# A change to a kernel

A Trainium2 kernel in raw Bass. Each change is traced through the code before it is run; then its result is given, and at the end why.

## The inputs

From the reference program:

~~~python
D_MODEL = 1024
BATCH = 1
SEQ = 256
DEPTH = 2
GRID_W = 64
CTX_LEN = 256
N_MIXERS = 2
NORM_EPS = 1e-6
N_MOD = 6
SSD_D_INNER = 2 * D_MODEL
SSD_HEAD_DIM = 64
SSD_N_HEADS = SSD_D_INNER // SSD_HEAD_DIM
SSD_N_GROUPS = 4
SSD_D_STATE = 128
SSD_CONV = 5
SSD_CHUNK = 128
SSD_CONV_DIM = SSD_D_INNER + 2 * SSD_N_GROUPS * SSD_D_STATE
SSD_IN_DIM = SSD_D_INNER + SSD_CONV_DIM + 2 * SSD_N_HEADS
ATT_HEAD_DIM = 64
ATT_Q_HEADS = D_MODEL // ATT_HEAD_DIM
ATT_KV_HEADS = 4
ATT_GROUP = ATT_Q_HEADS // ATT_KV_HEADS
ATT_Q_BLOCK = 128
ATT_SCALE = ATT_HEAD_DIM ** -0.5
ROPE_THETA = 10000.0
ATT_QKV_DIM = (ATT_Q_HEADS + 2 * ATT_KV_HEADS) * ATT_HEAD_DIM
MOE_GROUPS = 4
MOE_EXPERTS_PER_GROUP = 8
MOE_EXPERTS = MOE_GROUPS * MOE_EXPERTS_PER_GROUP
MOE_TOP_K = 2
MOE_D_FF = D_MODEL // 2
MOE_ROW_BLOCK = 256
N_SSD_LAYERS = (DEPTH + 1) // 2
N_ATT_LAYERS = DEPTH // 2
kernel_name = "hybrid_ssd_gqa_hmoe_dit"
~~~

The reference program's inputs, by name, type and shape:

~~~text
x: float32 [1, 256, 1024]
c: float32 [1, 1024]
ctx: float32 [1, 256, 1024]
c_ctx: float32 [1024]
mod_w: float32 [2, 1024, 6144]
mod_b: float32 [2, 6144]
norm1_g: float32 [2, 1024]
norm2_g: float32 [2, 1024]
ssd_w_in: float32 [1, 1024, 5184]
ssd_conv_w: float32 [1, 5, 3072]
ssd_conv_b: float32 [1, 3072]
ssd_dt_bias: float32 [1, 2, 32]
ssd_a_log: float32 [1, 2, 32]
ssd_d: float32 [1, 32]
ssd_norm_g: float32 [1, 2048]
ssd_w_out: float32 [1, 2048, 1024]
att_w_qkv: float32 [1, 1024, 1536]
att_q_gain: float32 [1, 64]
att_k_gain: float32 [1, 64]
att_w_o: float32 [1, 1024, 1024]
moe_w_group: float32 [2, 1024, 4]
moe_b_group: float32 [2, 4]
moe_w_router: float32 [2, 1024, 32]
moe_b_router: float32 [2, 32]
moe_w_gate: float32 [2, 32, 1024, 512]
moe_w_up: float32 [2, 32, 1024, 512]
moe_w_down: float32 [2, 32, 512, 1024]
~~~

## The kernel

This version passes the check below. Parts that the changes do not touch are left out, as marked.

~~~python
from contextlib import ExitStack
import numpy as np
import concourse.bass as bass
from concourse import mybir
ALU = mybir.AluOpType
ACT = mybir.ActivationFunctionType
AX = mybir.AxisListType.X
F32 = mybir.dt.float32
I32 = mybir.dt.int32
U32 = mybir.dt.uint32
P = 128
D = 1024
# ... lines 13 to 22 left out
MODG = NMOD * D // MODC
DI = 2048
HEADS, HD, GROUPS, NS = 32, 64, 4, 128
HG = HEADS // GROUPS
TAPS = 5
XBC = DI + 2 * GROUPS * NS
NCH = XBC // P
# ... lines 30 to 33 left out
C_ID, C_LE, C_GT, C_GE, C_LT, C_ONE, C_IOTA = (i * P for i in range(7))
# ... lines 35 to 42 left out
C_N = C_FOLD + 64
# ... lines 44 to 46 left out
def consts_array():
# ... lines 48 to 54 left out
    half, row = np.divmod(np.arange(P)[:, None], BR)
# ... lines 56 to 66 left out
def hybrid_block(nc, a, out):
    ctx = ExitStack()
    with ctx:
# ... lines 70 to 81 left out
        A_XROW, A_AT, A_BCT, A_Y, A_H, A_WORK = A0, A0 + 8192, A0 + 12288, A0 + 18432, A0 + 26624, A0 + 30720
        ring_at = [0, SLOT, 2 * SLOT, A0, A0 + SLOT, A0 + 2 * SLOT]
        consts = sb("consts", [P, C_N])
# ... lines 85 to 91 left out
        ident = consts[:, C_ID:C_ID + P]
        psum = [ctx.enter_context(nc.psum_tensor(f"bank{i}", [P, COLS], F32)) for i in range(8)]
        mod_dram = dram("mod_dram", [2, 2, NMOD * D])
        f_dram = dram("f_dram", [NT * P, D])
        ac_dram = dram("ac_dram", [2, NT, GROUPS, HG * P])
# ... lines 97 to 104 left out
        U_EARLY = {unit: n for n, unit in enumerate(early)}
# ... lines 106 to 151 left out
        def moe_unit(j):
# ... lines 153 to 156 left out
            b, r = divmod(j - 2, 3)
# ... lines 158 to 164 left out
        def unit_source(n):
            if n < U_Z:
                kind, m = early[n]
                if kind == "mod":
                    l, r = divmod(m, MODU)
# ... lines 170 to 176 left out
            if n < U_MOE[0]:
                half, part = divmod(n - U_WOUT, 2)
# ... lines 179 to 210 left out
        def bc(v, axis, n):
            v = v.unsqueeze(axis)
            return v.to_broadcast([n if i == axis else m for i, m in enumerate(v.shape)])
# ... lines 214 to 219 left out
        NG = 2 * MODG
# ... lines 221 to 226 left out
        def mod_pe(pe, units):
            for q in units:
                g, u = divmod(q, 4)
# ... lines 230 to 247 left out
        def mod_dve(dve, units):
            for q in units:
                g, u = divmod(q, 4)
# ... lines 251 to 257 left out
        def mod_bias_pool(pool, g):
            l, c = divmod(g, MODG)
# ... lines 260 to 262 left out
        def mod_pool(pool):
            for g in range(NG):
                pool.wait_ge(mod_ev, g + 1)
                if g + 2 < NG:
                    mod_bias_pool(pool, g + 2)
                l, c = divmod(g, MODG)
# ... lines 269 to 273 left out
        def mod_wait(eng, groups):
            eng.wait_ge(mod_st[0], 32 * ((groups + 1) // 2))
            eng.wait_ge(mod_st[1], 32 * (groups // 2))
# ... lines 277 to 290 left out
        def norm1_pool(pool, l):
# ... lines 292 to 295 left out
            if l:
                mod_wait(pool, MODG + 1)
# ... lines 298 to 318 left out
        def norm1_act(act, l):
            act.wait_ge(n1_A, 2 * l + 2)
            for i in range(0, 8, 2):
                s, kp = divmod(i, 4)
                act.wait_ge(n1_tp, 8 * l + i + 1)
                for kk in range(2):
                    k = 2 * kp + kk
                    ev = nc.scalar.activation(aT[l][:, k, s * SEQ:(s + 1) * SEQ], psum[N1B[i % 6]][:, kk * SEQ:(kk + 1) * SEQ],
                                              ACT.Identity, bias=modcol[:, s, 0, k:k + 1], scale=modcol[:, s, 2, k:k + 1])
# ... lines 328 to 335 left out
        def norm1_dve(dve, l):
            dve.wait_ge(n1_cols, 16 + 48 * l)
            if l == 0:
                dve.wait_ge(n1_mc, 1)
                mc = psum[6][:, 0:4 * KD].rearrange("p (k w s) -> p w s k", w=2, s=2)
                nc.vector.scalar_tensor_tensor(modcol[:, :, 2, :], mc[:, 1], 1.0, bc(gcol[:, :], 1, 2),
# ... lines 342 to 348 left out
            for i in range(1, 8, 2):
                s, kp = divmod(i, 4)
# ... lines 351 to 356 left out
        def norm1_pe(pe, l):
            if l:
                pe.wait_ge(moe_out, 1)
            for i in range(8):
                s, kp = divmod(i, 4)
                pe.wait_ge(n1_xn, NT * l + 2 * s + 2)
                if i == 6 and l == 0:
                    mod_pe(pe, range(MOD_FIRST))
                    mod_cols_pe(pe)
                if i >= 6:
                    pe.wait_ge((n1_ea, n1_ed)[i % 2], 4 * l + (i - 6) // 2 + 1)
                for kk in range(2):
                    for t in range(2):
                        c = kk * SEQ + t * P
                        tp = nc.tensor.transpose(psum[N1B[i % 6]][:, c:c + P], xn[l][:, 2 * s + t, 2 * kp + kk::KD],
                                                 ident)
                tp.then_inc(n1_tp, 1)
        def mod_cols_pe(pe):
            pe.wait_ge(mod_ev, 1)
            for k in range(KD):
                for half in range(2):
                    mm = nc.tensor.matmul(psum[6][64 * half:64 * half + 64, 4 * k:4 * k + 4], lhsT=mrow[:, 0, k::KD],
                                          rhs=consts[:, C_PICK + 4 * half:C_PICK + 4 * half + 4], start=True, stop=True,
                                          skip_group_check=True)
            mm.then_inc(n1_mc, 1)
        xrow = region(A_XROW, 8192, "p (g t c) -> p g t c", g=GROUPS, t=NT)
        BT = region(A_BCT, 2048, "p (g n) -> p g n", g=GROUPS)
        CT = region(A_BCT + 2048, 2048, "p (g n) -> p g n", g=GROUPS)
        Brow = region(A_BCT + 4096, 2048, "p (t g n) -> p t g n", t=NT, g=GROUPS)
        PADW = SEQ + TAPS - 1
        cin = region(A_WORK, 4 * PADW, "p (b s n) -> p b s n", b=2, s=2)
        cacc = region(A_WORK + 1040, 1024, "p (b n) -> p b n", b=2)
        cxT = region(A_WORK + 2064, 1024, "p (b n) -> p b n", b=2)
        convw = region(A_WORK + 3088, NCH * TAPS, "p (c j) -> p c j", c=NCH)
        convb = region(A_WORK + 3208, NCH)
        wdt = region(A_Y + 3072, KD * 64, "p (k n) -> p k n", k=KD)
        sw_in = sem("sw_in")
        cv_pad = sem("cv_pad")
        cv_in = sem("cv_in")
        cv_out = sem("cv_out")
        cv_silu = sem("cv_silu")
        cv_tp = sem("cv_tp")
        cv_row = sem("cv_row")
        DECAYS_AT = 3
        NROW = 20
        def conv_pe(pe):
            def transposes(c):
                pe.wait_ge(cv_silu, c + 1)
                if c >= 2:
                    pe.wait_ge(cv_row, c - 1)
                for t in range(NT):
                    src = cxT[:, c % 2, t * P:(t + 1) * P] if c < 16 else BT[:, c - 16, t * P:(t + 1) * P]
                    tp = nc.tensor.transpose(psum[4 + c % 2][:, t * P:(t + 1) * P], src, ident)
                tp.then_inc(cv_tp, 1)
            pe.wait_ge(n1_ea, 4)
            pe.wait_ge(n1_ed, 4)
            dt_pe(pe)
            for c in range(NCH):
                if c == DECAYS_AT:
                    decay_pe(pe)
                if c % 4 == 0:
                    unit_wait(pe, U_EARLY["xbc", c // 4])
                w = unit(U_EARLY["xbc", c // 4])
                if c >= 2:
                    pe.wait_ge(cv_in, c - 1)
                for k in range(KD):
                    mm = nc.tensor.matmul(psum[c % 2][:, :], lhsT=w[:, k, (c % 4) * P:(c % 4 + 1) * P],
                                          rhs=aT[0][:, k, :], start=(k == 0), stop=(k == KD - 1))
                    if c == 0 and k == 3:
                        dt_sum_pe(pe)
# ... lines 427 to 432 stand in the diff
            for c in range(NCH + 3):
                if c == DECAYS_AT:
                    decay_act(act)
                if c == DECAYS_AT + 1:
                    for d in range(2):
# ... lines 438 to 443 stand in the diff
                        act.wait_ge(cv_out, c - 1)
                    nc.scalar.activation(cin[:, c % 2, :, 2:2 + SEQ], psum[c % 2][:, :].rearrange(
                        "p (s n) -> p s n", s=2), ACT.Copy).then_inc(cv_in, 1)
                if 1 <= c < NCH + 1:
                    d = c - 1
                    act.wait_ge(cv_out, d + 1)
                    if 2 <= d < 16:
                        act.wait_ge(cv_tp, d - 1)
                    to = cxT[:, d % 2, :] if d < 16 else BT[:, d - 16, :] if d < 20 else CT[:, d - 20, :]
                    nc.scalar.activation(to, cacc[:, d % 2, :], ACT.Silu, bias=convb[:, d:d + 1]).then_inc(cv_silu, 1)
                if 3 <= c < NROW + 3:
                    d = c - 3
                    act.wait_ge(cv_tp, d + 1)
                    to = xrow[:, d // 4, :, d % 4 * P:(d % 4 + 1) * P] if d < 16 else Brow[:, :, d - 16, :]
                    nc.scalar.activation(to, psum[4 + d % 2][:, :].rearrange("p (t n) -> p t n", t=NT),
                                         ACT.Copy).then_inc(cv_row, 1)
        def conv_dve(dve):
            for b in range(2):
                nc.vector.memset(cin[:, b, :, :], 0.0).then_inc(cv_pad, 1)
            dve.wait_ge(sw_in, 16 * 5)
# ... lines 464 to 469 stand in the diff
                acc = cacc[:, c % 2, :].rearrange("p (s n) -> p s n", s=2)
                link(dve, nc.vector.tensor_scalar(acc, cin[:, c % 2, :, 0:SEQ], convw[:, c, 0:1], None, ALU.mult))
                for j in range(1, TAPS):
                    st = nc.vector.scalar_tensor_tensor(acc, cin[:, c % 2, :, j:j + SEQ], convw[:, c, j:j + 1], acc,
                                                        ALU.mult, ALU.add)
                    if j < TAPS - 1:
                        link(dve, st)
                st.then_inc(cv_out, 1)
                mod_dve(dve, mod_after(c))
        dtT = A_WORK + 6144
        dt = region(dtT, 256, "p (t d h) -> p t d h", t=NT, d=2)
        dtA = region(dtT + 256, 256, "p (d t h) -> p d t h", t=NT, d=2)
        acol = region(A_Y + 7168, 256, "p (d t h) -> p d t h", t=NT, d=2)
        acT = region(A_Y + 7424, 256, "p (d n) -> p d n", d=2)
        EX = region(dtT + 512, 768, "p (d t w h) -> p d t w h", d=2, t=NT, w=3)
        wend = region(dtT + 1280, 256, "p (d t h) -> p d t h", d=2, t=NT)
        tmp6 = [region(A_WORK + 4096 + 256 * i, 256) for i in range(6)]
        dtb = region(A_WORK + 5632, 64)
        alog = region(A_WORK + 5696, 64)
        nega = region(A_WORK + 5760, 64)
        dtrow = region(A_Y + 2048, 512)
        dt_mm = sem("dt_mm")
        dt_T = sem("dt_T")
        dt_x = sem("dt_x")
        dt_u = sem("dt_u")
        dt_w = sem("dt_w")
        dt_l = sem("dt_l")
        dt_A = sem("dt_A")
        ex_mm = sem("ex_mm")
        ex_ev = sem("ex_ev")
        ex_ac = sem("ex_ac")
        ac_st = sem("ac_st")
        wend_ok = sem("wend_ok")
        def dt_pe(pe):
            pe.wait_ge(sw_in, 16 * 5)
            for k in range(4):
                for j in range(2):
                    mm = nc.tensor.matmul(psum[6][64 * j:64 * j + 64, :], lhsT=wdt[:, 4 * j + k, :],
                                          rhs=aT[0][:, 4 * j + k, :], start=(k == 0), stop=(k == 3), skip_group_check=True)
            mm.then_inc(dt_mm, 1)
        def dt_sum_pe(pe):
            pe.wait_ge(dt_T, 1)
            for t in range(NT):
                mm = nc.tensor.matmul(psum[7][:, t * 64:(t + 1) * 64], lhsT=dtrow[:, t * P:(t + 1) * P],
                                      rhs=consts[:, C_FOLD:C_FOLD + 64], start=True, stop=True)
            mm.then_inc(dt_mm, 1)
        def dt_dve(dve):
            x, r, w, m, u, lg = tmp6
            dve.wait_ge(dt_mm, 2)
            link(dve, nc.vector.tensor_tensor(x.rearrange("p (t n) -> p t n", t=NT),
                                              psum[7][:, 0:256].rearrange("p (t n) -> p t n", t=NT),
                                              bc(dtb, 1, NT), ALU.add))
            nc.vector.tensor_scalar(r, x, 0.0, None, ALU.max)
            nc.vector.scalar_tensor_tensor(w, x, -1.0, x, ALU.mult, ALU.max).then_inc(dt_x, 1)
            dve.wait_ge(dt_u, 2)
            link(dve, nc.vector.tensor_scalar(w, u, 1.0, None, ALU.add))
            nc.vector.tensor_scalar(m, w, 1.0, None, ALU.is_equal).then_inc(dt_w, 1)
            dve.wait_ge(dt_w, 1)
            dve.wait_ge(dt_l, 1)
            link(dve, nc.vector.scalar_tensor_tensor(w, w, -1.0, m, ALU.add, ALU.add))
            link(dve, nc.vector.reciprocal(w, w))
            link(dve, nc.vector.tensor_tensor(w, w, lg, ALU.mult))
            link(dve, nc.vector.tensor_tensor(w, w, m, ALU.add))
            link(dve, nc.vector.tensor_tensor(w, w, u, ALU.mult))
            dtf = dt.rearrange("p t d h -> p (t d h)")
            link(dve, nc.vector.tensor_tensor(dtf, w, r, ALU.add))
            link(dve, nc.vector.tensor_scalar(nega, nega, -1.0, None, ALU.mult))
            nc.vector.tensor_tensor(dtA.rearrange("p d t h -> p t d h"), dt,
                                    bc(nega.rearrange("p (d h) -> p d h", d=2), 1, NT), ALU.mult).then_inc(dt_A, 1)
        def decay_dve(dve):
            for d in range(2):
                dve.wait_ge(ex_ev, d + 1)
                rows = psum[7][:, 0:384].rearrange("p (t w h) -> p t w h", t=NT, w=3)
                nc.vector.tensor_copy(acol[:, d], rows[:, :, 0, :])
# ... lines 544 to 546 left out
        def dt_act(act):
            x, r, w, m, u, lg = tmp6
            act.wait_ge(dt_mm, 1)
            nc.scalar.activation(dtrow, psum[6][:, :], ACT.Copy).then_inc(dt_T, 1)
            act.wait_ge(sw_in, 16 * 5)
            nc.scalar.activation(nega, alog, ACT.Exp).then_inc(dt_u, 1)
            act.wait_ge(dt_x, 1)
            nc.scalar.activation(u, w, ACT.Exp, scale=-1.0).then_inc(dt_u, 1)
            act.wait_ge(dt_w, 1)
            nc.scalar.activation(lg, w, ACT.Ln).then_inc(dt_l, 1)
        def decay_act(act):
            for d in range(2):
                act.wait_ge(ex_mm, d + 1)
                nc.scalar.activation(EX[:, d].rearrange("p t w h -> p (t w h)"), psum[7][:, 0:384],
                                     ACT.Exp).then_inc(ex_ev, 1)
        def decay_pe(pe):
            pe.wait_ge(dt_A, 1)
            for d in range(2):
                if d:
                    pe.wait_ge(ex_ac, 1)
                upto, after = ((C_LE, C_GT), (C_GE, C_LT))[d]
                for t in range(NT):
                    for w, c in enumerate((upto, after, C_ONE)):
                        at = (t * 3 + w) * HEADS
                        mm = nc.tensor.matmul(psum[7][:, at:at + HEADS], lhsT=consts[:, c:c + P],
                                              rhs=dtA[:, d, t, :], start=True, stop=True)
                mm = nc.tensor.matmul(psum[7][:, 384:512], lhsT=dtA[:, d].rearrange("p t h -> p (t h)"),
                                      rhs=consts[:, upto:upto + P], start=True, stop=True)
                mm.then_inc(ex_mm, 1)
        y = region(A_WORK, 4096, "p (b t n) -> p b t n", b=2, t=NT)
        xdt = region(A_WORK + 4096, 1024, "p (b r n) -> p b r n", b=2, r=HG)
        xw = region(A_WORK + 5120, 1024, "p (b r n) -> p b r n", b=2, r=HG)
        ytmp = region(A_WORK + 7680, COLS)
        zs = region(A_Y, 1024, "p (b n) -> p b n", b=2)
        xd = region(A_Y + 1024, 1024, "p (b r n) -> p b r n", b=2, r=HG)
        acB = region(A_Y + 2048, 2048, "p (b r n) -> p b r n", b=2, r=HG)
        EB = region(A_Y + 4096, 2048, "p (b r n) -> p b r n", b=2, r=HG)
        h = region(A_Y + 6144, 1024, "p (d n) -> p d n", d=2)
        cbm = region(A_Y + 7680, 512, "p (t d n) -> p t d n", t=2, d=2)
# ... lines 586 to 588 left out
        dskip = small(HEADS)
        ngain = small(16)
        gss = small(16, "p (g t) -> p g t", g=GROUPS)
        gms = small(16, "p (g t) -> p g t", g=GROUPS)
        grs = small(16, "p (g t) -> p g t", g=GROUPS)
        STEPS = [(0, 2), (1, 3), (0, 3), (1, 2), (0, 0), (1, 1), (0, 1), (1, 0)]
        FIRST = (0, 1, 4, 5)
        SK, NH = len(STEPS), len(STEPS) - 2
        NI = GROUPS * SK
        ZT = [3, 2, 1, 0]
        GATED = {2: 0, 3: 1, 6: 2, 7: 3}
        sc_in = sem("sc_in")
        sc_ac = [sem(f"sc_ac{i}") for i in range(2)]
        sc_xdt = sem("sc_xdt")
        sc_xw = sem("sc_xw")
        sc_xd = sem("sc_xd")
        sc_cb = sem("sc_cb")
        sc_seg = sem("sc_seg")
        sc_e = sem("sc_e")
        sc_cbm = sem("sc_cbm")
        sc_mix = sem("sc_mix")
        sc_y = sem("sc_y")
        sc_st = sem("sc_st")
        sc_yev = sem("sc_yev")
        sc_h = sem("sc_h")
        fin_in = sem("fin_in")
        z_silu = sem("z_silu")
        z_mul = sem("z_mul")
        gn_ss = sem("gn_ss")
        gn_ms = sem("gn_ms")
        gn_rs = sem("gn_rs")
        gn_y = sem("gn_y")
        gn_tp = sem("gn_tp")
        gn_T = sem("gn_T")
        m1_x = sem("m1_x")
        def heads(v, g):
            return v[:, g * HG:(g + 1) * HG]
        def firsts(i):
            g, k = divmod(i, SK)
            return 4 * g + sum(f < k for f in FIRST)
        def scan_pool(pool):
            pool.wait_ge(wend_ok, 2)
            pool.wait_ge(sc_in, 32)
            for i in range(NI):
                g, k = divmod(i, SK)
                d, t = STEPS[k]
                b = i % 2
                if k == 0:
                    pool.wait_ge(cv_row, 4 * (g + 1))
                x_g = xrow[:, g, t, :].rearrange("p (r n) -> p r n", r=HG)
                if i >= 2:
                    pool.wait_ge(sc_y, i - 1)
                nc.gpsimd.tensor_tensor(xdt[:, b], x_g, bc(heads(dt[:, t, d], g), 2, HD), ALU.mult).then_inc(sc_xdt, 1)
                if k < NH:
                    n = NH * g + k
                    if n >= 2:
                        pool.wait_ge(sc_st, n - 1)
                    nc.gpsimd.tensor_tensor(xw[:, n % 2], x_g, bc(heads(wend[:, d, t], g), 2, HD), ALU.mult).then_inc(
                        sc_xw, 1)
                if k in FIRST:
                    if i >= 4:
                        pool.wait_ge(sc_yev, i - 3)
                    nc.gpsimd.tensor_tensor(xd[:, firsts(i) % 2], x_g, bc(heads(dskip, g), 2, HD), ALU.mult).then_inc(
                        sc_xd, 1)
                if k == 1 and g:
                    grs_pool(pool, g - 1)
            pool.wait_ge(sc_cb, 4 * GROUPS)
            for s in range(2):
                pool.dma_start(gate1[:, s, :], mod_dram[0, s:s + 1, 2 * D:3 * D].to_broadcast([P, D])).then_inc(
                    fin_in, 16)
            grs_pool(pool, GROUPS - 1)
# ... lines 660 to 665 stand in the diff
                if part == 0:
                    if n % NT == 0:
# ... lines 668 to 673 stand in the diff
                    mm = nc.tensor.matmul(psum[n % 2][:, :], lhsT=aT[0][:, k, t * P:(t + 1) * P], rhs=w[:, k, :],
# ... lines 675 to 701 stand in the diff
                    pe.wait_ge(sc_h, NH * g + k - 1)
                    nc.tensor.matmul(psum[6][:, :], lhsT=CT[:, g, t * P:(t + 1) * P], rhs=h[:, d, :],
                                     start=True, stop=True)
                pe.wait_ge(sc_mix, i + 1)
                pe.wait_ge(sc_xdt, i + 1)
                for r in range(HG):
                    mm = nc.tensor.matmul(psum[5][:, r * HD:(r + 1) * HD], lhsT=EB[:, b, r, :], rhs=xdt[:, b, r, :],
                                          start=True, stop=True)
                mm.then_inc(sc_y, 1)
                if k < NH:
                    n = NH * g + k
                    if k == 0:
                        pe.wait_ge(cv_row, 16 + g + 1)
                    pe.wait_ge(sc_xw, n + 1)
                    if n >= 1:
                        pe.wait_ge(sc_h, n)
                    nc.tensor.matmul(psum[7][:, :], lhsT=Brow[:, t, g, :],
                                     rhs=xw[:, n % 2].rearrange("p r n -> p (r n)"), start=True, stop=True).then_inc(
                        sc_st, 1)
                if g and k >= 4:
                    turn(pe, g - 1, k - 4)
        def turn(pe, g, q):
            i = 4 * g + q
            if q == 0:
                pe.wait_ge(gn_y, NT * (g + 1))
            if i >= 2:
                pe.wait_ge(gn_T, i - 1)
            for t in range(NT):
                tp = nc.tensor.transpose(psum[2 + i % 2][:, t * P:(t + 1) * P], y[:, g % 2, t, q * P:(q + 1) * P], ident)
            tp.then_inc(gn_tp, 1)
        WB = [0, 1, 4, 5, 6, 7, 2, 3]
        def finish_pe(pe):
            pe.wait_ge(z_silu, NT * GROUPS)
            pe.wait_ge(sc_cbm, 4 * GROUPS)
            pe.wait_ge(gn_T, 12)
            for n in range(4):
                half, part = divmod(n, 2)
                if n == 1:
                    for q in range(4):
                        turn(pe, GROUPS - 1, q)
                    pe.wait_ge(gn_T, 16)
                unit_wait(pe, U_WOUT + n)
                w = unit(U_WOUT + n)
                for t in range(NT):
                    if n == 0 and t == 3:
                        pe.wait_ge(sc_yev, NI)
                    if n == 2 and t == 0:
                        pe.wait_ge(sc_h, NH * GROUPS)
                    for c in range(8):
# ... lines 751 to 762 stand in the diff
                    act.wait_ge(z_mul, n - 1)
                    act.wait_ge(gn_ss, n - 1)
                nc.scalar.activation(zs[:, n % 2, :], psum[n % 2][:, :], ACT.Silu).then_inc(z_silu, 1)
            def square(n):
                g, t = n // NT, ZT[n % NT]
                act.wait_ge(z_mul, n + 1)
                nc.scalar.activation(zs[:, n % 2, :], y[:, g % 2, t, :], ACT.Square,
                                     accum_out=gss[:, g, t:t + 1]).then_inc(gn_ss, 1)
            def evac(i):
                g = i // 4
                act.wait_ge(sc_xdt, SK * (g + 1))
                act.wait_ge(sc_xw, NH * (g + 1))
                act.wait_ge(sc_xd, 4 * (g + 1))
# ... lines 776 to 805 stand in the diff
                    if i >= kk + 3 and (i - kk - 3) % SK == 0:
                        square(4 * ((i - kk - 3) // SK) + j)
                if g and k in (6, 7):
                    evac(4 * (g - 1) + k - 6)
                if g >= 2 and k in (0, 1):
# ... lines 811 to 836 stand in the diff
                y_g = y[:, g % 2, t, :]
                n = firsts(i)
                if k in FIRST and g >= 2:
                    dve.wait_ge(gn_tp, 4 * (g - 1))
                dve.wait_ge(sc_y, i + 1)
                if k < 2:
                    dve.wait_ge(sc_xd, n + 1)
                    nc.vector.tensor_tensor(y_g, psum[5][:, :], xd[:, n % 2].rearrange("p r n -> p (r n)"),
                                            ALU.add).then_inc(sc_yev, 1)
                else:
                    link(dve, nc.vector.tensor_tensor(ytmp.rearrange("p (r n) -> p r n", r=HG),
                                                      psum[6][:, :].rearrange("p (r n) -> p r n", r=HG),
                                                      bc(heads(EX[:, d, t, 0], g), 2, HD), ALU.mult))
                    if k in FIRST:
                        link(dve, nc.vector.tensor_tensor(ytmp, ytmp, psum[5][:, :], ALU.add))
                        dve.wait_ge(sc_xd, n + 1)
                        nc.vector.tensor_tensor(y_g, ytmp, xd[:, n % 2].rearrange("p r n -> p (r n)"),
                                                ALU.add).then_inc(sc_yev, 1)
                    else:
                        nc.vector.tensor_tensor(ytmp, ytmp, psum[5][:, :], ALU.add).then_inc(sc_yev, 1)
                        dve.wait_ge(sc_yev, i + 1)
                        link(dve, nc.vector.tensor_tensor(y_g, y_g, ytmp, ALU.add))
                if k < NH:
                    dve.wait_ge(sc_st, NH * g + k + 1)
                    if k < 2:
                        nc.vector.tensor_copy(h[:, d, :], psum[7][:, :]).then_inc(sc_h, 1)
                    else:
                        hv = h[:, d, :].rearrange("p (r n) -> p r n", r=HG)
                        link(dve, nc.vector.tensor_tensor(hv, hv, bc(heads(EX[:, d, t, 2], g), 2, HD), ALU.mult))
                        nc.vector.tensor_tensor(h[:, d, :], h[:, d, :], psum[7][:, :], ALU.add).then_inc(sc_h, 1)
                if k in GATED:
                    n = 4 * g + GATED[k]
                    dve.wait_ge(z_silu, n + 1)
                    nc.vector.tensor_tensor(y_g, y_g, zs[:, n % 2, :], ALU.mult).then_inc(z_mul, 1)
            def mean(g):
                dve.wait_ge(gn_ss, NT * (g + 1))
                nc.vector.tensor_scalar(gms[:, g, :], gss[:, g, :], 1.0 / GW, EPS, ALU.mult, ALU.add).then_inc(gn_ms, 1)
            def norm(g):
                dve.wait_ge(gn_rs, g + 1)
# ... lines 876 to 886 stand in the diff
                if g and k == 2:
                    norm(g - 1)
            mean(GROUPS - 1)
            norm(GROUPS - 1)
        def finish_dve(dve):
            dve.wait_ge(fin_in, 32)
            for i in range(2 * NT):
                half, t = divmod(i, NT)
                cs = slice(half * COLS, (half + 1) * COLS)
                dve.wait_ge(wout_mm, 2 * NT * half + NT + t + 1)
                link(dve, nc.vector.tensor_tensor(otmp[:, i % 2, :], psum[WB[i]][:, :], gate1[:, t // 2, cs], ALU.mult))
                nc.vector.tensor_tensor(xin[:, t, cs], xin[:, t, cs], otmp[:, i % 2, :], ALU.add).then_inc(m1_x, 1)
        M0 = A_BCT
        gate2 = region(M0, 2048, "p (s d) -> p s d", s=2)
        mA = region(M0 + 2048, 2048, "p (s d) -> p s d", s=2)
        mB = region(M0 + 4096, 2048, "p (s d) -> p s d", s=2)
        gain2 = region(M0 + 6144, D)
        frow = region(M0 + 7168, 2048, "p (b d) -> p b d", b=2)
        fT = region(M0 + 9216, 2048, "p (b k n) -> p b k n", b=2, k=KD)
        wrt = region(M0 + 11264, KD * (EG + E), "p (k n) -> p k n", k=KD)
        brt = region(M0 + 11552, EG + E)
        NR = EG + E
        r_at = [M0 + 11600]
        def route_tile(size, pattern=None, **dims):
            v = region(r_at[0], size, pattern, **dims)
            r_at[0] += size
            assert r_at[0] <= M0 + 14336
            return v
        t_n = dict(t=NT)
        r_lg = route_tile(NT * NR, "p (t n) -> p t n", **t_n)
        r_gp = route_tile(NT * 8, "p (t n) -> p t n", **t_n)
        r_gm = route_tile(NT * 8, "p (t n) -> p t n", **t_n)
        r_gi = route_tile(NT * 8, "p (t n) -> p t n", **t_n).bitcast(U32)
        r_gf = route_tile(NT)
        r_g1 = route_tile(NT * EG, "p (t n) -> p t n", **t_n)
        r_ge = route_tile(NT * EG, "p (t n) -> p t n", **t_n)
        r_gs = route_tile(NT)
        r_es = route_tile(NT * 8, "p (t n) -> p t n", **t_n)
        r_em = route_tile(NT * 8, "p (t n) -> p t n", **t_n)
        r_ei = route_tile(NT * 8, "p (t n) -> p t n", **t_n).bitcast(U32)
        r_ef = route_tile(NT * 2, "p (t n) -> p t n", **t_n)
        r_d = route_tile(NT)
        r_w = route_tile(2 * NT, "p (k t) -> p k t", k=2)
        r_one = route_tile(2 * NT * E, "p (k t n) -> p k t n", k=2, t=NT)
        r_m = route_tile(NT * E, "p (t n) -> p t n", **t_n)
        r_r = route_tile(NT * E, "p (t n) -> p t n", **t_n)
        r_q = route_tile(NT * E, "p (t n) -> p t n", **t_n)
        r_tmp = region(M0 + 6144, NT * E, "p (t n) -> p t n", **t_n)
        r_tmp2 = region(M0 + 6144 + 256, EG * NT * 8, "p (t g n) -> p t g n", t=NT, g=EG)
        r_slot = route_tile(2 * NT, "p (k t) -> p k t", k=2)
        r_sloti = route_tile(2 * NT, "p (k t) -> p k t", k=2).bitcast(U32)
        r_pos = route_tile(2 * NT, "p (k t) -> p k t", k=2)
        r_posi = route_tile(2 * NT, "p (k t) -> p k t", k=2).bitcast(U32)
        r_blk = route_tile(2 * NT, "p (k t) -> p k t", k=2)
        r_ov = route_tile(E)
        r_ovc = route_tile(E)
        r_b1 = route_tile(E)
        r_zero = route_tile(E)
        NOVM = overflow_blocks(NT * P)
        r_ove = route_tile(NOVM)
        r_ovi = route_tile(NOVM + 1).bitcast(I32)
        NBM = E // 2 + NOVM
        r_ovm = region(M0 + 6144 + 512, NOVM * E, "p (m e) -> p m e", parts=1, m=NOVM)
        r_tok = route_tile(NBM).bitcast(U32)
        r_ovidx = route_tile(1).bitcast(U32)
        r_to = route_tile(E)
        r_toi = route_tile(E).bitcast(U32)
        r_Q = region(M0 + 9216, 2 * P, "p (b n) -> p b n", b=2)
        r_R = region(M0 + 9216 + 2 * P, 2 * NBM, "p (b n) -> p b n", b=2)
        n2_in = sem("n2_in")
        n2_g2 = sem("n2_g2")
# ... lines 958 to 982 left out
        def norm2_pool(pool, l):
            ns = (2, 1)[l]
            if l == 0:
                pool.wait_ge(sc_y, NI)
# ... lines 987 to 990 left out
            mod_wait(pool, NG if l else MODG)
            for s in range(ns):
                pool.dma_start(mA[:, s, :], mod_dram[l, s:s + 1, 4 * D:5 * D].to_broadcast([P, D])).then_inc(n2_in, 16)
                pool.dma_start(mB[:, s, :], mod_dram[l, s:s + 1, 3 * D:4 * D].to_broadcast([P, D])).then_inc(n2_in, 16)
            pool.dma_start(gain2, a["norm2_g"][l:l + 1, :].to_broadcast([P, D])).then_inc(n2_in, 16)
            pool.dma_start(wrt[:, :, 0:EG], a["moe_w_group"][l].rearrange("(p k) n -> p k n", k=KD)).then_inc(n2_in, 16)
            pool.dma_start(wrt[:, :, EG:], a["moe_w_router"][l].rearrange("(p k) n -> p k n", k=KD)).then_inc(n2_in, 16)
            pool.dma_start(brt[:, 0:EG], a["moe_b_group"][l:l + 1, :].to_broadcast([P, EG])).then_inc(n2_in, 16)
            pool.dma_start(brt[:, EG:], a["moe_b_router"][l:l + 1, :].to_broadcast([P, E])).then_inc(n2_in, 16)
            pool.wait_ge(n2_ms, l + 1)
            nc.gpsimd.tensor_tensor(rstd[:, :], ms[:, :], mhalf[:, :], ALU.pow).then_inc(n2_rstd, 1)
            for s in range(ns):
                pool.dma_start(gate2[:, s, :], mod_dram[l, s:s + 1, 5 * D:6 * D].to_broadcast([P, D])).then_inc(n2_g2, 16)
        N2_IN = [16 * 9, 16 * 16]
        def norm2_act(act, l):
# ... lines 1006 to 1021 left out
            nc.scalar.activation(r_ge[:, 0:nt], r_ge[:, 0:nt], ACT.Exp).then_inc(rt_e1, 1)
            act.wait_ge(rt_d1, 2 * l + 2)
            nc.scalar.activation(r_d[:, 0:nt], r_d[:, 0:nt], ACT.Exp).then_inc(rt_e1, 1)
        def norm2_pe(pe, l):
# ... lines 1026 to 1051 left out
            for t in range(nt):
                for u in range(t + 1):
                    c = C_LT if u == t else C_ONE
                    nc.tensor.matmul(psum[7][:, t * E:(t + 1) * E], lhsT=consts[:, c:c + P], rhs=r_m[:, u, :],
                                     start=(u == 0), stop=(u == t))
            for u in range(nt):
                mm = nc.tensor.matmul(psum[7][:, nt * E:(nt + 1) * E], lhsT=consts[:, C_ONE:C_ONE + P],
# ... lines 1059 to 1066 left out
        def norm2_dve(dve, l):
# ... lines 1068 to 1098 left out
            link(dve, V.tensor_tensor(r_lg[:, T], psum[6][:, 0:nt * NR].rearrange("p (t n) -> p t n", t=nt),
                                      bc(brt, 1, nt), ALU.add))
# ... lines 1101 to 1107 left out
            V.tensor_tensor(r_ge[:, T], r_lg[:, T, 0:EG], r_gm[:, T, 0:1].to_broadcast([P, nt, EG]),
                            ALU.subtract).then_inc(rt_d1, 1)
            link(dve, V.tensor_copy(r_gf[:, T], r_gi[:, T, 0]))
            link(dve, V.tensor_tensor(r_g1[:, T], bc(consts[:, C_E:C_E + EG], 1, nt), bc(r_gf[:, T], 2, EG),
                                      ALU.is_equal))
            link(dve, V.tensor_tensor(r_tmp2[:, T], r_lg[:, T, EG:].rearrange("p t (g n) -> p t g n", g=EG),
                                      bc(r_g1[:, T], 3, EPG), ALU.mult))
# ... lines 1115 to 1126 left out
            for k in range(2):
                ins = V.tensor_tensor(r_one[:, k, T], bc(consts[:, C_E:C_E + E], 1, nt), bc(r_pos[:, k, T], 2, E),
# ... lines 1129 to 1145 left out
            link(dve, V.tensor_tensor(r_b1, r_b1, consts[:, C_B0:C_B0 + E], ALU.subtract))
            link(dve, V.tensor_scalar(r_q[:, T], r_r[:, T], float(BR), None, ALU.is_ge))
            link(dve, V.tensor_tensor(r_q[:, T], r_q[:, T], bc(r_b1, 1, nt), ALU.mult))
            link(dve, V.tensor_tensor(r_r[:, T], r_r[:, T], bc(consts[:, C_B0:C_B0 + E], 1, nt), ALU.add))
# ... lines 1150 to 1164 left out
            for i in range(2 * nt):
                k, t = divmod(i, nt)
                if i >= 2:
                    dve.wait_ge(rt_tokp, 2 * t0 + i - 1)
                V.tensor_scalar(r_Q[:, i % 2, :], consts[:, C_IOTA:C_IOTA + P], r_pos[:, k, t:t + 1], None,
                                ALU.is_equal)
                V.tensor_scalar(r_R[:, i % 2, 0:nb], consts[:, C_IOTA:C_IOTA + nb], r_blk[:, k, t:t + 1],
                                consts[:, C_TOK + t:C_TOK + t + 1], ALU.is_equal, ALU.mult).then_inc(rt_qr, 1)
            link(dve, V.tensor_tensor(r_ovm[:, 0:nov], bc(r_ovc[0:1, :], 1, nov), bc(consts[0:1, C_IOTA:C_IOTA + nov], 2, E),
# ... lines 1174 to 1180 left out
            link(dve, V.scalar_tensor_tensor(r_to, cnt, consts[:, C_ROW:C_ROW + 1], consts[:, C_OUT:C_OUT + E],
# ... lines 1182 to 1227 left out
        def clear_ys_sp(sp):
            zero = bc(consts[:, C_ZERO:C_ZERO + P], 1, KD)
            sp.wait_ge(sc_mix, 4)
# ... lines 1231 to 1268 left out
        def moe_pool(pool, l):
# ... lines 1270 to 1303 left out
            for t in range(nt):
# ... lines 1305 to 1307 left out
                for k, buf in enumerate(cy):
# ... lines 1309 to 1311 left out
        def moe_pe(pe, l):
# ... lines 1313 to 1338 left out
            def x_side(b, i=None):
                q, n = b // 2, n0 + (3 * b - 1 if b else 0)
                pairs = at_round(i, BODIES // 2, E // 2 * l + q)
                if b % 2 == 0:
                    pe.wait_ge(moe_xg[q % 2], at_round(i, 16 * BODIES // 4, 16 * (E // 4 * l + q // 2 + 1)))
                    for half, out in enumerate((moe_xa, moe_xd)):
# ... lines 1345 to 1352 left out
                for which, done in enumerate((moe_gate, moe_up)):
# ... lines 1354 to 1388 left out
        def moe_act(act, l):
# ... lines 1390 to 1438 left out
            for t in range(tiles[l]):
                b, q = t % 2, base_t[l] + t
                act.wait_ge(cb_in[b], 32 * (q // 2 + 1))
                nc.scalar.activation(cy[0][:, b], cy[0][:, b], ACT.Identity, scale=r_w[:, 0, t:t + 1]).then_inc(cb_s, 1)
# ... lines 1443 to 1533 left out
        def attn_pool(pool):
            pool.wait_ge(cb_x, NT)
            pool.dma_start(gate1a, mod_dram[1, 0:1, 2 * D:3 * D].to_broadcast([P, D])).then_inc(at_in, 16)
            pool.dma_start(rope, a["rope"]).then_inc(at_in, 16)
            pool.dma_start(qgain, a["att_q_gain"][0:1, :].to_broadcast([P, HD])).then_inc(at_in, 16)
            pool.dma_start(kgain, a["att_k_gain"][0:1, :].to_broadcast([P, HD])).then_inc(at_in, 16)
# ... lines 1540 to 1621 left out
        def attn_act(act):
            for i in range(4):
                act.wait_ge(qkv_mm, i + 1)
                u, t = divmod(i, 2)
# ... lines 1626 to 1635 left out
            for i in range(len(AI)):
# ... lines 1637 to 1639 left out
                nc.scalar.activation(prob[:, i % 2, :], psum[SB[i % 4]][:, :], ACT.Exp, bias=abias[:, i:i + 1], scale=SCALE,
# ... lines 1641 to 1645 left out
        def attn_dve(dve):
# ... lines 1647 to 1665 left out
            def turn_pairs(x, heads, tmp):
                n = NTL * heads * HD // 2
                T = [v[:, 0:n].rearrange("p (t h n) -> p t h n", t=NTL, h=heads) for v in tmp]
                c, s = bc(cos, 2, heads), bc(sin, 2, heads)
# ... lines 1670 to 1675 left out
            for t in range(NT):
                ins = V.tensor_tensor(k4[:, t], k4[:, t], bc(qk_rs[:, NQ + KVH * t:NQ + KVH * (t + 1)], 2, HD), ALU.mult)
            link(dve, ins)
            for t in range(NT):
                ins = V.tensor_tensor(k4[:, t], k4[:, t], bc(kgain, 1, KVH), ALU.mult)
# ... lines 1681 to 1683 left out
            link(dve, V.tensor_tensor(q3, q3, bc(qk_rs[:, 0:NQ], 2, HD), ALU.mult))
            link(dve, V.tensor_tensor(q3, q3, bc(qgain, 1, NQ), ALU.mult))
# ... lines 1686 to 1691 left out
            def output(q):
# ... lines 1693 to 1695 left out
                t, hh = divmod(q, 2)
                V.tensor_tensor(orow[:, t, hh * COLS:(hh + 1) * COLS].rearrange("p (h n) -> p h n", h=8),
                                psum[4 + q % 2][:, :].rearrange("p (h n) -> p h n", h=8),
                                bc(ainv[:, 8 * q:8 * q + 8], 2, HD), ALU.mult).then_inc(at_o, 1)
# ... lines 1700 to 1709 left out
            for i in range(2 * NTL):
                u, t = divmod(i, NTL)
# ... lines 1712 to 1719 left out
        def _(dve):
# ... lines 1721 to 1727 left out
            mod_wait(dve, NG)
# ... lines 1729 to 1738 left out
        def _(sp):
            sp.dma_start(xin[:, 0:2, :], a["x"][0].rearrange("(t p) d -> p t d", p=P)).then_inc(x_in, 16)
            sp.dma_start(xin[:, 2:4, :], a["ctx"][0].rearrange("(t p) d -> p t d", p=P)).then_inc(x_in, 16)
            sp.dma_start(consts[:, :], a["consts"]).then_inc(s_const, 16)
# ... lines 1743 to 1759 left out
        def _(pool):
# ... lines 1761 to 1763 left out
            for v, name in ((dtb, "ssd_dt_bias"), (alog, "ssd_a_log")):
                pool.dma_start(v, a[name].rearrange("a d h -> a (d h)").to_broadcast([P, 64])).then_inc(sw_in, 16)
            pool.dma_start(dskip, a["ssd_d"].to_broadcast([P, HEADS])).then_inc(sc_in, 16)
# ... lines 1767 to 1812 left out
def kernel(**inputs):
# ... lines 1814 to 1817 left out
    host["conv_w"] = conv_w[0].T.reshape(NCH, P, TAPS).transpose(1, 0, 2)
    host["conv_b"] = conv_b[0].reshape(NCH, P).T
    host["norm_cols"] = norm_g[0].reshape(DI // P, P).T
    host["consts"] = consts_array()
# ... lines 1822 to 1832 left out
~~~

## The check

Each version is built for the chip and then run in the instruction-level simulator with its race detector on. The run must end, and the outputs must be finite and agree with the reference within bounds. A version can fail by a data race, a semaphore race, a deadlock, NaN or inf, wrong values, a read of memory that it has not written, or a refusal by the build. The simulator fills memory that was never written with NaN and refuses most reads of bytes that still belong to an earlier tile. The race detector takes semaphore waits and drains, with what follows from them, as order. Queue order serves between TensorE's matmuls and transposes, except in the row-tile case below; on another engine it does not order a compute instruction's write after an earlier compute instruction's read, whatever the distance. It also counts as data races, when nothing orders them, two engines on one PSUM bank and 32-partition quadrant, reads included; two matmuls from different row tiles of one tiling mode into one bank and quadrant; and two Pool instructions in which different Q7 cores both read or both write the same 16 partitions, the cores being counted from each operand's start partition. A wait on an engine's compute instruction covers its earlier compute instructions. Most reads of SBUF or PSUM bytes last written under another tensor's name are refused, padding included.

## Change 1, to the kernel above

~~~diff
--- before.py
+++ after.py
@@ -427,6 +427,9 @@
                 mm.then_inc(cv_mm, 1)
                 if 2 <= c < NROW + 2:
                     transposes(c - 2)
+                if c == NCH - 2:
+                    pe.wait_ge(cv_row, 19)
+                    cb_pe(pe, 0)
                 mod_pe(pe, mod_after(c))
         def conv_act(act):
             act.wait_ge(cv_pad, 2)
@@ -438,6 +441,13 @@
                         act.wait_ge(ex_ac, d + 1)
                         act.dma_start(ac_dram[d].rearrange("t g (r n) -> (t g r) n", r=HG), acT[:, d, :]).then_inc(
                             ac_st, 16)
+                if c == DECAYS_AT + 4:
+                    act.wait_ge(ac_st, 32)
+                    act.wait_ge(dt_mm, 2)
+                    for i in range(2):
+                        rows_act(act, i)
+                if c in (20, 21):
+                    decays_act(act, c - 20)
                 if c < NCH:
                     act.wait_ge(cv_mm, c + 1)
                     if c >= 2:
@@ -464,6 +474,8 @@
             for c in range(NCH):
                 if c == DECAYS_AT:
                     decay_dve(dve)
+                if c == NCH - 1:
+                    mix_dve(dve, 0)
                 dve.wait_ge(cv_in, c + 1)
                 if c >= 2:
                     dve.wait_ge(cv_silu, c - 1)
@@ -660,6 +672,16 @@
         def grs_pool(pool, g):
             pool.wait_ge(gn_ms, g + 1)
             nc.gpsimd.tensor_tensor(grs[:, g, :], gms[:, g, :], mhalf[:, :], ALU.pow).then_inc(gn_rs, 1)
+        def cb_pe(pe, i):
+            g, k = divmod(i, SK)
+            t = STEPS[k][1]
+            if k == 0:
+                pe.wait_ge(cv_silu, 20 + g + 1)
+            n = firsts(i)
+            if n:
+                pe.wait_ge(sc_cbm, n)
+            nc.tensor.matmul(psum[4][:, 0:P], lhsT=BT[:, g, t * P:(t + 1) * P], rhs=CT[:, g, t * P:(t + 1) * P],
+                             start=True, stop=True).then_inc(sc_cb, 1)
         def scan_pe(pe):
             def gate(n, part):
                 g = n // NT
@@ -668,6 +690,8 @@
                         unit_wait(pe, U_Z + g)
                     if n >= 2:
                         pe.wait_ge(z_silu, n - 1)
+                    else:
+                        pe.wait_ge(cv_in, NCH - 1 + n)
                 w = unit(U_Z + g)
                 t = ZT[n % NT]
                 for k in range(4 * part, 4 * part + 4):
@@ -675,27 +699,13 @@
                                           start=(k == 0), stop=(k == KD - 1))
                 if part:
                     mm.then_inc(z_mm, 1)
-            def cb(i):
-                g, k = divmod(i, SK)
-                t = STEPS[k][1]
-                if k == 0:
-                    pe.wait_ge(cv_silu, 20 + g + 1)
-                n = firsts(i)
-                if n:
-                    pe.wait_ge(sc_cbm, n)
-                nc.tensor.matmul(psum[4][:, 0:P], lhsT=BT[:, g, t * P:(t + 1) * P], rhs=CT[:, g, t * P:(t + 1) * P],
-                                 start=True, stop=True).then_inc(sc_cb, 1)
-            pe.wait_ge(cv_in, NCH)
-            pe.wait_ge(ex_ev, 2)
             for i in range(NI):
                 g, k = divmod(i, SK)
                 d, t = STEPS[k]
                 b = i % 2
-                if i == 0:
-                    cb(0)
                 gate(i // 2, k % 2)
                 if (i + 1) % SK in FIRST and i + 1 < NI:
-                    cb(i + 1)
+                    cb_pe(pe, i + 1)
                 if i >= 1:
                     pe.wait_ge(sc_yev, i)
                 if k >= 2:
@@ -751,12 +761,29 @@
                         mm = nc.tensor.matmul(psum[WB[4 * half + t]][:, :], lhsT=yT[:, 8 * part + c, t * P:(t + 1) * P],
                                               rhs=w[:, c, :], start=(part == 0 and c == 0), stop=(part == 1 and c == 7))
                     mm.then_inc(wout_mm, 1)
+        def rows_act(act, i):
+            g, k = divmod(i, SK)
+            d, t = STEPS[k]
+            act.dma_start(acB[:, i % 2].rearrange("p r n -> p (r n)"),
+                          ac_dram[d, t, g:g + 1, :].to_broadcast([P, HG * P])).then_inc(sc_ac[i % 2], 16)
+        def decays_act(act, i):
+            g, k = divmod(i, SK)
+            d, t = STEPS[k]
+            b = i % 2
+            act.wait_ge(sc_ac[b], 16 * (i // 2 + 1))
+            if i >= 2:
+                act.wait_ge(sc_y, i - 1)
+            for r in range(HG):
+                hd = g * HG + r
+                seg = nc.scalar.activation(EB[:, b, r, :], acB[:, b, r, :], ACT.Relu, scale=-1.0,
+                                           bias=acol[:, d, t, hd:hd + 1])
+            seg.then_inc(sc_seg, 1)
+            act.wait_ge(sc_seg, i + 1)
+            if i + 2 < NI:
+                rows_act(act, i + 2)
+            decay = EB[:, b].rearrange("p r n -> p (r n)")
+            nc.scalar.activation(decay, decay, ACT.Exp, scale=-1.0).then_inc(sc_e, 1)
         def scan_act(act):
-            def load(i):
-                g, k = divmod(i, SK)
-                d, t = STEPS[k]
-                act.dma_start(acB[:, i % 2].rearrange("p r n -> p (r n)"),
-                              ac_dram[d, t, g:g + 1, :].to_broadcast([P, HG * P])).then_inc(sc_ac[i % 2], 16)
             def silu(n):
                 act.wait_ge(z_mm, n + 1)
                 if n >= 2:
@@ -776,30 +803,11 @@
                 act.wait_ge(gn_tp, i + 1)
                 nc.scalar.activation(yT[:, i, :], psum[2 + i % 2][:, :], ACT.Identity,
                                      scale=ngain[:, i:i + 1]).then_inc(gn_T, 1)
-            act.wait_ge(ac_st, 32)
-            act.wait_ge(cv_tp, 16)
             act.wait_ge(sc_in, 32)
-            act.wait_ge(dt_mm, 1)
-            for i in range(2):
-                load(i)
             for i in range(NI + 3):
                 g, k = divmod(i, SK)
-                if i < NI:
-                    d, t = STEPS[k]
-                    b = i % 2
-                    act.wait_ge(sc_ac[b], 16 * (i // 2 + 1))
-                    if i >= 2:
-                        act.wait_ge(sc_y, i - 1)
-                    for r in range(HG):
-                        hd = g * HG + r
-                        seg = nc.scalar.activation(EB[:, b, r, :], acB[:, b, r, :], ACT.Relu, scale=-1.0,
-                                                   bias=acol[:, d, t, hd:hd + 1])
-                    seg.then_inc(sc_seg, 1)
-                    act.wait_ge(sc_seg, i + 1)
-                    if i + 2 < NI:
-                        load(i + 2)
-                    nc.scalar.activation(EB[:, b].rearrange("p r n -> p (r n)"), EB[:, b].rearrange("p r n -> p (r n)"),
-                                         ACT.Exp, scale=-1.0).then_inc(sc_e, 1)
+                if 2 <= i < NI:
+                    decays_act(act, i)
                 if i >= 2 and i % 2 == 0 and i // 2 - 1 < NT * GROUPS:
                     silu(i // 2 - 1)
                 for kk, j in GATED.items():
@@ -811,26 +819,26 @@
                     evac(4 * (g - 2) + k + 2)
             for i in range(12, 16):
                 evac(i)
+        def masks_dve(dve, i):
+            k = i % SK
+            n = firsts(i)
+            tb = STEPS[k][1] % 2
+            dve.wait_ge(sc_cb, n + 1)
+            if i >= 2:
+                dve.wait_ge(sc_mix, i)
+            for d, m in enumerate((C_LE, C_GE)):
+                op = nc.vector.tensor_tensor(cbm[:, tb, d, :], psum[4][:, 0:P], consts[:, m:m + P], ALU.mult)
+            op.then_inc(sc_cbm, 1)
+            dve.wait_ge(sc_cbm, n + 1)
+        def mix_dve(dve, i):
+            d, t = STEPS[i % SK]
+            b = i % 2
+            if i % SK in FIRST:
+                masks_dve(dve, i)
+            dve.wait_ge(sc_e, i + 1)
+            nc.vector.tensor_tensor(EB[:, b], EB[:, b], bc(cbm[:, t % 2, d, :], 1, HG), ALU.mult).then_inc(
+                sc_mix, 1)
         def scan_dve(dve):
-            def masks(i):
-                k = i % SK
-                n = firsts(i)
-                tb = STEPS[k][1] % 2
-                dve.wait_ge(sc_cb, n + 1)
-                if i >= 2:
-                    dve.wait_ge(sc_mix, i)
-                for d, m in enumerate((C_LE, C_GE)):
-                    op = nc.vector.tensor_tensor(cbm[:, tb, d, :], psum[4][:, 0:P], consts[:, m:m + P], ALU.mult)
-                op.then_inc(sc_cbm, 1)
-                dve.wait_ge(sc_cbm, n + 1)
-            def mix(i):
-                d, t = STEPS[i % SK]
-                b = i % 2
-                if i % SK in FIRST:
-                    masks(i)
-                dve.wait_ge(sc_e, i + 1)
-                nc.vector.tensor_tensor(EB[:, b], EB[:, b], bc(cbm[:, t % 2, d, :], 1, HG), ALU.mult).then_inc(
-                    sc_mix, 1)
             def tail(i):
                 g, k = divmod(i, SK)
                 d, t = STEPS[k]
@@ -876,11 +884,11 @@
                 for t in range(NT):
                     y_g = y[:, g % 2, t, :]
                     nc.vector.tensor_scalar(y_g, y_g, grs[:, g, t:t + 1], None, ALU.mult).then_inc(gn_y, 1)
-            mix(0)
+            dve.wait_ge(cv_silu, NCH)
             for i in range(NI):
                 g, k = divmod(i, SK)
                 if i + 1 < NI:
-                    mix(i + 1)
+                    mix_dve(dve, i + 1)
                 tail(i)
                 if g and k == 1:
                     mean(g - 1)
~~~

### Trace

1. Hunks in order.
 - conv_pe: at c == 22, a wait `cv_row, 19` and `cb_pe(pe, 0)` (psum[4], BT, CT, sc_cb).
 - conv_act: at c == 7, waits on ac_st and dt_mm plus two `rows_act` (acB, sc_ac); at c = 20 and 21, `decays_act` (EB, acB, acol, sc_seg, sc_e).
 - conv_dve: `mix_dve(dve, 0)` ahead of c = 23 (psum[4], cbm, EB[0], sc_cbm, sc_mix).
 - `cb_pe` moves to the outer scope.
 - gate: n < 2 waits `cv_in, NCH - 1 + n` (psum[0], psum[1]).
 - scan_pe: `cb(0)` and the waits `cv_in, NCH` and `ex_ev, 2` go.
 - scan_act: waits on ac_st, cv_tp 16 and dt_mm 1 go, as do both loads; steps begin at 2.
 - masks and mix become outer functions; scan_dve begins with `cv_silu, NCH`.

2. Does cb_pe(0) collide in psum[4]? Transposes run for c-2 = 0..19, and even ones use `psum[4 + c % 2]`, so the last in bank 4 is 18. ACT evacuates it at act step 21, raising cv_row to 19. The new wait is exactly 19. Operands: BT[0] is silu d = 16 and CT[0] is d = 20, hence cv_silu 21, which is the value of `20 + g + 1`. Bank 4 and both operands are ready.

3. Can the new waits cycle? PE c = 22 needs cv_in 21 (ACT step 20), then cv_row 19 and cv_silu 21 (ACT step 21). ACT step 21 needs cv_mm 22, issued at PE c = 21, cv_out 21 from DVE c = 20, and cv_tp 19 from PE c = 20. DVE c = 20 needs cv_in 21 and cv_silu 19. None of these needs PE c = 22. DVE ahead of c = 23 needs sc_cb 1 and sc_e 1 (ACT step 20). ACT step 22 needs cv_mm 23, which PE posts before its cb wait, and cv_out 22. Any mod work of DVE after c = 22 follows PE's cb, which does not need it. The printed waits contain no cycle.

4. Early acB loads. acB covers A_Y+2048..4096. dtrow is A_Y+2048..2560 and wdt is A_Y+3072..3584. Their last PE reads are dt_sum_pe (dt_mm 2) and dt_pe (dt_mm 1). `act.wait_ge(dt_mm, 2)` covers both, and through dt_T the write of dtrow. The source ac_dram is stored at ACT step 4 by two DMAs; the wait for 32 is the full total of both, as the Trainium skill's DMA page requires for landed data. Each acB buffer has its own sc_ac semaphore, and `rows_act(act, i + 2)` follows the sc_seg wait, so the overwrite comes after the Relu reads.

5. Early EB. EB is A_Y+4096..6144, disjoint from acol at 7168..7424, acT at 7424..7680, wdt and dtrow. acol is written by decay_dve; ACT already passed ex_ac 2 at step 4 (the increment's own line is left out). Relu to Exp is joined by sc_seg. `decays_act` for 0 and 1 needs no sc_y. Step 2 in scan_act waits for sc_y 1, then 16 * 2 on sc_ac[0]; that matches the old counts.

6. mix_dve(0): cbm is A_Y+7680..8192, with nothing printed on those bytes in conv. n = 0 waits for sc_cb 1, then sc_cbm 1 before cbm is read. mix_dve(1) calls cb n = 1; PE's cb_pe(1) waits for sc_cbm 1, so the DVE read of bank 4 is finished.

7. DVE tail(0) writes y[:, 0, 2], A_WORK+1024..1536, over cin and cacc bytes. `dve.wait_ge(cv_silu, NCH)` implies cv_out 24 and all ACT reads of cacc, plus the last cin reads. cxT bytes are read by PE transposes, and sc_y 1 covers those. This restores what sc_e used to imply for SBUF.

8. gate banks: n = 0 writes psum[0], last conv user c = 22, evacuated at cv_in 23. The wait is 23. n = 1 begins at i = 2, psum[1], last user c = 23, and waits for 24. Bank 7, where ex_ev was dropped: cv_row 19 at PE comes after ACT's decay_act, and ACT also waited for ex_ac 2 before its DMA. So the old readers of bank 7 are covered.

9. Who now covers bank 5? Transpose 19 writes `psum[4 + 1]`, and ACT reads it as d = 19 at ACT step 22, raising cv_row to 20. In that step the order is cv_in 23, silu 21, then this read. The next bank 5 user is scan PE i = 0: `nc.tensor.matmul(psum[5]...)`. Formerly PE had waited for cv_in 24, from ACT step 23, which followed this read. That wait is gone. Remaining waits before the matmul:
 - `cv_in, 23`: posted before the bank 5 read, in the same step. It covers nothing later.
 - cb_pe(1): sc_cbm 1. The DVE did that ahead of c = 23, having only cv_in 23 and cv_silu 21 behind it.
 - `sc_mix, 1`: needs sc_e 1, now from ACT step 20. Before the change it followed the whole of conv_act.
 - `sc_xdt, 1`: pool waited for wend_ok 2, sc_in 32 and cv_row 4 on printed lines.
 - `cv_row, 17` comes after the bank 5 matmuls, and is less than 20.
 No printed wait gives cv_row 20 or cv_in 24.

10. Could an unprinted chain close it? mod_pool waits for mod_ev on every group. If it precedes scan_pool and the last mod unit is evacuated in `mod_dve(dve, mod_after(23))`, then sc_xdt 1 would imply DVE c = 23 and cv_in 24, covering the read. The definition of mod_after and the pool block's call order are left out, so this stays open. PE's own mod waits and the U_Z unit wait are left out too.

11. Is it a real collision if unordered? The PSUM page of the Trainium skill says a TensorE write and a ScalarE read of one bank and quadrant at once is an error, and a write over an unread transpose also spoils Brow for B chunk 3. Both span all 128 partitions.

12. Remaining: removed cv_tp 16 guarded acB against nothing printed beyond step 4. Banks 2, 3 and 6 keep their old users; psum[6] is written at k = 2, after sc_yev, whose DVE side waited for cv_silu 24. After tail(0), sc_yev 1 covers cv_silu 24 and with it cv_row 20, but that is only from i = 1.

13. Weighing: the waits form no cycle, counts agree, and SBUF reuse is covered. The one open place is psum[5] at i = 0 against the ACT evacuation of row chunk 19, where removing `pe.wait_ge(cv_in, NCH)` and moving both sc_e and `mix_dve(dve, 0)` earlier take away the old orders. Only the unprinted mod schedule might supply another. The forecast, on the printed lines, is a data race in bank 5.

Verdict before the run: it fails with a data race (chance of passing: 42 in 100).

### Result

The version failed with a data race.

~~~text
PsumBankConflict: PSUM bank conflict (core 0): PE WRITE(bank5) and the earlier Activation READ(bank5) both use PSUM bank 5, partitions 0-31, and nothing orders them: the earlier instruction is Activation instruction #109 and engine PE is only synchronized with Activation instructions through #107.
Prior Instruction I-3282 : ACT Activation wait:S[cv_tp]>=20 out=[dt.float32@mem_set+29056:[[51200, 128], [512, 4], [1, 128]]] in=[dt.float32@bank5_set:[[512, 128], [1, 512]], 0, 1, 0] func=ActivationFunctionType.Copy  update:S[cv_row]++1
Current Instruction I-5028 :  PE Matmult wait:S[sc_xdt]>=1 out=[dt.float32@bank5_set:[[512, 128], [1, 64]]] in=[dt.float32@mem_set+47104:[[51200, 128], [1, 64]], dt.float32@mem_set+34816:[[51200, 128], [1, 128]]] start_tensor_calc=True stop_tensor_calc=True tile_size=(128, 128) tile_position=(0, 0) 
~~~

## Trying a fix

Step 9 found it. PE I-5028 is the first bank 5 matmul of `scan_pe`, and Activation #109 (I-3282) is the evacuation of row chunk 19, which raises cv_row to 20. PE is ordered only through Activation #107. PE needs cv_row 20 before that matmul, after the gate.

~~~diff
--- before.py
+++ after.py
@@ -713,4 +713,6 @@
                     nc.tensor.matmul(psum[6][:, :], lhsT=CT[:, g, t * P:(t + 1) * P], rhs=h[:, d, :],
                                      start=True, stop=True)
+                if i == 0:
+                    pe.wait_ge(cv_row, NROW)
                 pe.wait_ge(sc_mix, i + 1)
                 pe.wait_ge(sc_xdt, i + 1)
~~~

cv_row reaches NROW = 20 exactly with the read that the message names, so the first bank 5 write follows it. ACT step 22 needs cv_mm 23, cv_out 22 and cv_tp 20, all raised without the scan matmuls, so no cycle arises. Banks 0, 1, 4 and 7 have waits on their last readers. What remains is a second conflict that this one hid, in left-out mod or unit lines; that is less likely than a pass. Chance of passing: 84 in 100.

The patched version failed with a data race.

~~~text
RaceCondition: Single-core race (core 0)
WRITE(mem) without proper synchronization with prior op READ(mem) that updates mod_st0 to 80, but this WRITE only waited on mod_st0 >= 64. The prior op is SDMA packets on SWDGE queue 0 (qPoolDynamic) engines 0,1,2,3 (#28 on engine 0).
Prior Instruction I-2341 :  PL DMACopy wait:S[mod_ev]>=5 out=[dt.float32@mod_dram_set+14336:[[512, 4], [1, 512]]] in=[dt.float32@mem_set+30720:[[1638400, 4], [1, 512]]] queue=qPoolDynamic mode=Copy oob_is_err=True cce_op=AluOpType.bypass single_packet=False ant_dge_precooked=False  update:S[mod_st0]+=16
Current Instruction I-3305 : ACT Activation wait:S[z_mm]>=1 out=[dt.float32@mem_set+30720:[[51200, 128], [1, 512]]] in=[dt.float32@bank0_set:[[512, 128], [1, 512]], 0, 1, 0] func=ActivationFunctionType.Silu  update:S[z_silu]++1
~~~

### A second try, on top of the first

The first fault is gone: PE passed bank 5 and ACT reached `silu(0)`. One that it hid now shows. I-2341 is a Pool store of `mod_pool` for g = 4 (mod_ev 5), reading partitions 0, 32, 64 and 96 at mem_set+30720 and raising mod_st0 to 80. I-3305 is `silu(0)`, writing `zs[:, 0]` at A_Y, the same 30720. ACT has only mod_st0 64 behind it. Its waits sc_y 1 and z_mm 1 follow sc_xdt, sc_mix 1 and cv_row 20, but none counts that store. Moving mix 0 ahead of c = 23 likely removed the left-out order. The repair must give ACT the landed stores. The odd groups likely stage under `zs[:, 1]`, so mod_st1 is waited for as well; `mod_wait(act, NG)` supplies 96 on both.

~~~diff
--- before.py
+++ after.py
@@ -807,4 +807,5 @@
                                      scale=ngain[:, i:i + 1]).then_inc(gn_T, 1)
             act.wait_ge(sc_in, 32)
+            mod_wait(act, NG)
             for i in range(NI + 3):
                 g, k = divmod(i, SK)
~~~

With MODG = 3 and NG = 6, each mod_st semaphore totals 96, so the wait counts every store before any write to `zs`. The mod units come before U_Z in the unit order, and Pool must run `mod_pool` before `scan_pool`, so the stores need nothing from ACT's scan and no cycle is likely. The risk is another left-out buffer whose order also came from the end of the DVE conv loop. Chance of passing: 77 in 100.

The patched version passed the check.

The first repair's run no longer reports bank 5, and the last run reports nothing with both hunks in place; the second hunk was not run alone, and the patched version was not run on a chip. The patch cures both faults. It also makes `decays_act(act, 2)` wait for the mod stores, though only the writes of `zs` need them. The second try guessed at left-out lines for the lost order, the staging under `zs[:, 1]`, the totals of 96 and Pool's call order. Its "left-out order" is likely the printed line `mod_wait(dve, NG)` of the DVE block, whose neighbours alone are left out. The message names only `mod_st[0]`, so no run shows that the wait on `mod_st[1]` is needed.

## Why change 1 failed

Bank 5: the check and the PSUM page of the Trainium skill ask for order between a TensorE write and a ScalarE read of one bank and quadrant. Before the change `pe.wait_ge(cv_in, NCH)` gave it, since ACT's step 23 copy follows the read. On a chip an overlap raises `PSUM_COLLISION`, and an early matmul would overwrite transposed B data not yet copied to `Brow`. Chip behaviour: not run.

Bytes of `zs`: a DMA may read its source until it completes, so an engine's write to those bytes needs an order after that read; a wait that counts the DMA's completion gives it. A wait for 64 on `mod_st[0]` does not count a store that brings it to 80. The store's waits on `mod_ev` order its start, not its end. Before the change `sc_mix` 1 followed all of `conv_dve` and whatever the DVE block runs between it and `scan_dve`, and it reached ACT through `sc_y` 1 ahead of `silu(0)`; now it follows only c = 22. The DVE block contains `mod_wait(dve, NG)`, which counts every mod store. If it stands between the two calls, as is likely, it gave the old order, and `mix_dve(dve, 0)` now runs ahead of it. The lines around it are left out, so this is inferred. `mod_wait(act, NG)` asks ACT for the stores themselves.

The trace in hindsight. The forecast was right about the first fault, and by the reported cause. Step 9 decided it, and it holds: among the printed waits before the bank 5 matmul it finds neither `cv_row` 20 nor `cv_in` 24. The result settles step 10's doubt, since the unprinted mod schedule gave no order for that read.

The trace missed the second fault. Step 13 says that SBUF reuse is covered, and the first repair's run contradicts it: step 7 asks only about `y` over the conv buffers, and no step asks what last read the bytes of `zs` at A_Y. Step 13's "The one open place is psum[5]" is false for the same reason. Step 10 had the mod work in view, but only as a source of order for bank 5, and no step asks what `mod_wait(dve, NG)` in the DVE block had ordered.

Two slips change no conclusion: in step 5 `decays_act` waits on `sc_ac[0]` before `sc_y`, not after it, and in step 6 `mix_dve(1)` does not call cb; it calls `masks_dve`, which waits for the matmul that PE issues in `cb_pe`. Step 5 on `ex_ac` and step 12 on banks 2, 3 and 6 rested partly on left-out lines; the patched version's run reports nothing there.

To carry over. When a blanket wait is replaced by narrower ones or a producer moves earlier, list every PSUM bank that the next phase touches and every SBUF region that it writes, and find for each an order after its earlier readers and writers, DMAs that read it as a source included; an increment posted earlier in the same loop step does not cover a later read.
